# A change to a kernel

A Trainium2 kernel in Tile. Each change is traced through the code before it is run; then its result is given, and at the end why.

## The inputs

From the reference program:

~~~python
D_MODEL = 1024
BATCH = 1
SEQ = 128
DEPTH = 2
DEC_BATCH = 1
DEC_SEQ = 1024
PAST_LEN = 128
GRID_W = 64
HEAD_DIM = 64
NA_WIDTH = D_MODEL // 4
NA_HEADS = NA_WIDTH // HEAD_DIM
NA_WIN_R = 8
NA_WIN_C = 16
MLA_WIDTH = D_MODEL // 2
MLA_V = 64
MLA_HEADS = MLA_WIDTH // MLA_V
MLA_NOPE = 64
MLA_ROPE = 32
MLA_Q_RANK = 3 * D_MODEL // 8
MLA_KV_RANK = D_MODEL // 4
SGU_WIDTH = D_MODEL // 4
SGU_GROUPS = 4
SGU_CHUNK = 128
D_FF = 11 * D_MODEL // 4
CONV_W = 3
ROPE_THETA = 10000.0
EPS = 1e-6
Q_BLOCK = 128
NEG_INF = -1e30
NA_SCALE = HEAD_DIM ** -0.5
MLA_SCALE = (MLA_NOPE + MLA_ROPE) ** -0.5
PROJ_SIZES = (NA_WIDTH, NA_WIDTH, NA_WIDTH, MLA_Q_RANK, MLA_KV_RANK, MLA_ROPE, 2 * SGU_WIDTH)
IN_WIDTH = sum(PROJ_SIZES)
kernel_name = 'hybrid_na_mla_sgu_diffusion_step'
~~~

The reference program's inputs, by name, type and shape:

~~~text
x_prompt: float32 [1, 128, 1024]
x_sample: float32 [1, 1024, 1024]
cache_na_k: float32 [1, 2, 128, 4, 64]
cache_na_v: float32 [1, 2, 128, 4, 64]
cache_mla_ckv: float32 [1, 2, 128, 256]
cache_mla_krope: float32 [1, 2, 128, 32]
c: float32 [1, 1024]
c_ctx: float32 [1024]
w_mod: float32 [2, 1024, 6144]
b_mod: float32 [2, 6144]
g_mix: float32 [2, 1024]
w_in: float32 [2, 1024, 1952]
na_rpb: float32 [2, 4, 15, 31]
g_cq: float32 [2, 384]
w_uq: float32 [2, 384, 768]
g_ckv: float32 [2, 256]
w_ukv: float32 [2, 256, 1024]
g_sgu: float32 [2, 256]
w_sgu: float32 [2, 4, 128, 128]
b_sgu: float32 [2, 4, 128]
w_out: float32 [2, 1024, 1024]
g_ffn: float32 [2, 1024]
w_ffn_in: float32 [2, 1024, 5632]
ffn_conv_w: float32 [2, 3, 5632]
ffn_conv_b: float32 [2, 5632]
w_ffn_out: float32 [2, 2816, 1024]
g_final: float32 [1024]
~~~

## The kernel

This version passes the check below. Parts that the changes do not touch are left out, as marked.

~~~python
from contextlib import ExitStack
import numpy as np
import concourse.bass as bass
import concourse.tile as tile
from concourse import mybir
from concourse._compat import with_exitstack
F32 = mybir.dt.float32
F32R = mybir.dt.float32r
I32 = mybir.dt.int32
BF16 = mybir.dt.bfloat16
AF = mybir.ActivationFunctionType
ALU = mybir.AluOpType
# ... lines 13 to 15 left out
L = 2
D = 1024
T = 1152
G = 384
EPS = 1e-6
NEG = -1e30
NA_SCALE = 0.125
MLA_SCALE = float(np.float32(96.0) ** np.float32(-0.5))
FF = 22
# ... lines 25 to 31 stand in the diff
NS = 3
V_GM, V_GF, V_GCQ, V_GCKV, V_CB, V_CW, V_BM, V_GFIN = 0, 8, 16, 19, 21, 65, 197, 245
NVEC = 253
def wtiles(c):
# ... lines 36 to 49 left out
class WeightStream:
# ... lines 51 to 55 left out
        self.split = {}
    def _load(self, j):
        while len(self.loaded) <= j and len(self.loaded) < len(self.e):
            ap, n, kind = self.e[len(self.loaded)]
            raw = self.K.wr.tile([128, 1024], F32, tag="wraw", name="wraw")
            self.K.nc.sync.dma_start(out=raw[:, 0:n], in_=ap)
            self.loaded.append(raw)
# ... lines 63 to 73 left out
        self.split[j] = hl
    def next(self):
# ... lines 76 to 82 left out
        raw = self.loaded[j]
# ... lines 84 to 94 left out
    def h(self, k, g):
        return self._unit(g, k, 0)
    def l(self, k, g):
        return self._unit(g, k, 1)
class Wide:
    def __init__(self, hh, hl):
        self.hh, self.hl = hh, hl
    def h(self, k, g):
        return self.hh[k][:, g * G:(g + 1) * G]
    def l(self, k, g):
        return self.hl[k][:, g * G:(g + 1) * G]
class Kern:
    def __init__(self, ctx, tc, io):
        self.ctx, self.tc, self.nc, self.io = ctx, tc, tc.nc, io
        P = lambda name, bufs, **kw: ctx.enter_context(tc.tile_pool(name=name, bufs=bufs, **kw))
        self.cp = P("cst", 1)
# ... lines 111 to 117 left out
        self.st_p = P("st", 6)
        self.dp = P("dr", 1, space=DRAM)
# ... lines 120 to 122 left out
    def slot(self, name, dt=F32):
        return self.sp.tile([128, T], dt, tag="s", name=name)
    def tmp(self, name="tmp", dt=F32):
        return self.tmp_p.tile([128, 512], dt, tag="tmp", name=name)
    def sqt(self):
        return self.sq_p.tile([128, G], F32, tag="sq", name="sq")
    def st(self, name):
        return self.st_p.tile([128, 32], F32, tag="st", name=name)
# ... lines 131 to 137 stand in the diff
        last = len(order) - 1
        for i, k in enumerate(order):
            mm(ps, wh(k), xh(k), start=(i == 0), stop=False)
            mm(ps, wh(k), xl(k), start=False, stop=False)
# ... lines 142 to 149 stand in the diff
        self.imask = c[:, C_IM:C_IM + 10]
        self.ones = c[:, C_ON:C_ON + 3]
        self.zero = c[:, C_ON + 3:C_ON + 4]
        self.vec = [self.cp.tile([128, NVEC], F32, name=f"vec{l}") for l in range(L)]
        self.mod = [self.cp.tile([128, 48, 2], F32, name=f"mod{l}") for l in range(L)]
        self.mpart = self.cp.tile([128, 48, 2], F32, name="mpart")
        self.a1 = [self.cp.tile([128, 8, 2], F32, name=f"a1_{l}") for l in range(L)]
        self.a2 = [self.cp.tile([128, 8, 2], F32, name=f"a2_{l}") for l in range(L)]
        self.junk = self.cp.tile([128, 1024], BF16, name="junk")
# ... lines 159 to 165 stand in the diff
        for i in range(2):
            t = self.ptp.tile([128, 1024], F32, tag="pt", name="sc")
            nc.scalar.dma_start(out=t, in_=bass.AP(tensor=cc.tensor, offset=cc[i].offset, ap=[[0, 128], [1, 1024]]))
            nc.scalar.activation(out=t, in_=t, func=AF.Silu)
            self.sc.append(t)
    def mod_tile(self, l, t, conds=(0, 1), raw=None):
        nc = self.nc
        if raw is None:
            raw = self.wm.tile([128, 1024], F32, tag="wm", name="wm")
            nc.sync.dma_start(out=raw, in_=self.io["wmodT"][l, t])
        for c in conds:
            i = nc.vector.scalar_tensor_tensor(
                out=self.junk[:, 0:1024], in0=raw, scalar=1.0, in1=self.sc[c], op0=ALU.mult, op1=ALU.mult,
                accum_out=self.mpart[:, t, c:c + 1])
        return i
    def mod_finish(self, l, c0, c1, conds=(0, 1)):
# ... lines 182 to 191 left out
    def m(self, l, chunk, k, cond):
        return self.mod[l][:, 8 * chunk + k, cond:cond + 1]
    @staticmethod
    def segs(g):
        return [(0, 128, 1), (128, 384, 0)] if g == 0 else [(g * G, (g + 1) * G, 0)]
    def rsqrt(self, ps, n):
        nc = self.nc
        v, y, t = self.st("rv")[:, 0:n], self.st("ry")[:, 0:n], self.st("rt")[:, 0:n]
        nc.vector.tensor_scalar(out=v, in0=ps, scalar1=EPS, scalar2=None, op0=ALU.add)
        nc.vector.tensor_scalar(out=y.bitcast(I32), in0=v.bitcast(I32), scalar1=1, scalar2=None,
                                op0=ALU.logical_shift_right)
        nc.vector.tensor_scalar(out=y.bitcast(I32), in0=y.bitcast(I32), scalar1=-1.0,
                                scalar2=float(0x5F3759DF), op0=ALU.mult, op1=ALU.add)
        for _ in range(3):
            nc.vector.tensor_tensor(out=t, in0=y, in1=y, op=ALU.mult)
# ... lines 207 to 225 stand in the diff
            t = self.sqt()
            sq(t)
            (eng or nc.gpsimd).tensor_tensor(out=self.srcs[g][0], in0=self.srcs[g][0], in1=t, op=ALU.add)
    def stats(self, srcs, onecol, ps):
        for j in range(3):
            for i, s in enumerate(srcs):
                self.nc.tensor.matmul(ps[:, j:j + 1], s[:, j * 128:(j + 1) * 128], self.ones[:, onecol:onecol + 1],
                                      start=(i == 0), stop=(i == len(srcs) - 1))
    def bcast(self, ps, y):
# ... lines 235 to 245 stand in the diff
        return self.pT.tile([128, 512], F32, tag="T", name=name)
    def obank(self, name):
        return self.pO.tile([128, 512], F32, tag="O", name=name)
    def anybank(self, name):
        self.nb += 1
        return self.sbank(name) if self.nb % 2 else self.bank(name)
    def norm_group(self, x, l, a, shc, g, f, R=None):
# ... lines 253 to 269 stand in the diff
                 lambda k: f.h(k, g), lambda k: f.l(k, g), n, order)
    def xw(self, ps, f, t, W, w, n=8):
        o = slice((t % 3) * 128, (t % 3 + 1) * 128)
        self.mm3(ps, lambda k: f.h(k, t // 3)[:, o], lambda k: f.l(k, t // 3)[:, o],
                 lambda k: W[0](k), lambda k: W[1](k), n)
    def proj(self, W, f, n=8, w=128, order=(0, 1, 2)):
        for g in order:
            ps = self.bank("pj")[:, 0:G]
            self.wx(ps, W, f, g, n, w)
            yield g, slice(g * G, (g + 1) * G), ps
    def tok_weights(self, kper, w):
        his, los = [], []
        for k0 in range(0, 8, kper):
# ... lines 283 to 289 stand in the diff
        return f(his), f(los)
    def mixer(self, l, box):
        f, norm = box.pop()
        odram = self.dp.tile([4, 128, T], F32, name=f"odram{l}")
        mix = self.sgu(l, f, odram, (1, 2, 0) if l == 0 else (0, 1, 2), norm)
        norm = None
        cq, ckv, sums = self.latents(l, f)
        mix()
        mix = None
        self.lat_norm(l, cq, ckv, sums)
        sums = None
        mla = self.mla(l, cq, ckv)
        cq = ckv = None
        self.na(l, f, odram, mla)
        ob = mla["go"]()
        mla = None
        return self.out_proj(l, ob, odram)
    def sgu(self, l, f, odram, order, norm):
        nc, io = self.nc, self.io
        misc, tabk = self.slot("misc"), self.slot("tabk")
        nc.scalar.dma_start(out=misc[:, 0:512], in_=io["wsT"][l])
        bs = io["bs"]
        for h in range(2):
            nc.scalar.dma_start(
                out=misc[64 * h:64 * h + 64, 512:768].rearrange("p (a b) -> p a b", b=128),
                in_=bass.AP(tensor=bs.tensor, offset=bs[l, h].offset, ap=[[0, 64], [256, 2], [1, 128]]))
        gs = io["gsgu"]
        nc.scalar.dma_start(out=misc[:, 768:1024],
                            in_=bass.AP(tensor=gs.tensor, offset=gs[l].offset, ap=[[0, 128], [1, 256]]))
# ... lines 319 to 340 stand in the diff
            va = vg[t // 3][:, (t % 3) * 256:(t % 3) * 256 + 256]
            nc.scalar.activation(out=va, in_=ps[:, 0:256], func=AF.Gelu_apprx_tanh)
            sq = self.tmp("vsq")
            nc.scalar.activation(out=sq[:, 0:256], in_=va, func=AF.Square, accum_out=ss[:, t:t + 1])
            if t == 0:
                nc.vector.tensor_copy(self.krtok[:, 0, :], ps[:, 256:288])
                nc.gpsimd.dma_start(out=io["nkr"][l], in_=self.krtok[:, 0, :])
            else:
                r = self.tmp("kr")
                nc.vector.tensor_tensor(out=r[:, 0:64], in0=ps[:, 256:320], in1=tabk[:, (t - 1) * 64:t * 64],
# ... lines 351 to 357 stand in the diff
        def mix():
            oc = [self.slot("oc") for _ in range(2)]
            vt = lambda t: vg[t // 3][:, (t % 3) * 256:(t % 3) * 256 + 256]
# ... lines 361 to 382 stand in the diff
    def latents(self, l, f):
        nc = self.nc
        raws, sums = [], []
        for n in (3, 2):
            s = self.slot("ssum")
            for i in range(n):
                W, _ = self.W.next()
                r = self.slot("lat")
                for g, cs, ps in self.proj(W, f):
                    nc.vector.tensor_copy(r[:, cs], ps)
                    if i == 0:
                        nc.scalar.activation(out=s[:, cs], in_=r[:, cs], func=AF.Square)
                    else:
                        t = self.tmp("lsq")
                        nc.scalar.activation(out=t[:, 0:G], in_=r[:, cs], func=AF.Square)
# ... lines 398 to 404 stand in the diff
        nc, vec = self.nc, self.vec[l]
        for g in range(3):
            cs = slice(g * G, (g + 1) * G)
            for raws, onecol, gcol, bank in ((ckv, 2, V_GCKV, self.obank), (cq, 1, V_GCQ, self.sbank)):
                R = self.rstd([sums[onecol - 1][:, cs]], onecol, bank("R"))
                for k, r in enumerate(raws):
                    nc.vector.scalar_tensor_tensor(out=r[:, cs], in0=r[:, cs], scalar=vec[:, gcol + k:gcol + k + 1],
                                                   in1=R, op0=ALU.mult, op1=ALU.mult)
        for k in range(2):
            nc.sync.dma_start(out=self.io["nckv"][l, k], in_=ckv[k][:, 0:128])
    def emit_T(self, u, i):
# ... lines 416 to 418 left out
        Tt = self.bank("T")
        for b, (s, pc) in enumerate(blocks):
            nc.tensor.transpose(Tt[:, b * 128:(b + 1) * 128], u["P"][s][:, pc:pc + 128], self.I)
        if i % 2 == 0:
            u["pt"] = self.ptp.tile([128, 1024], F32, tag="pt", name="PT")
        PT = u["pt"][:, (i % 2) * 512:(i % 2) * 512 + n]
        (nc.scalar.copy if u["cp"][i] == "A" else nc.vector.tensor_copy)(PT, Tt[:, 0:n])
        u["PT"][i] = PT
    def emit_PV(self, u, i):
# ... lines 428 to 431 left out
        PT = u["PT"].pop(i)
        for w, c0, n, o0, grp in u["pv"][i]:
# ... lines 434 to 436 left out
    def emit_fin(self, u):
# ... lines 438 to 449 left out
        for s in range(2):
            cs = slice(s * 128, s * 128 + 128)
# ... lines 452 to 454 left out
    def run_units(self, units):
        prev = None
        for u in units + [None]:
# ... lines 458 to 467 left out
            if u:
                u["tot"] = [0, 0]
                for b in u["pv"]:
                    for *_, grp in b:
# ... lines 472 to 477 left out
            if prev:
                self.emit_fin(prev)
                for fn in prev.get("after", ()):
                    fn()
            prev = u
# ... lines 483 to 501 stand in the diff
        def head(h):
            i, hh = h // 2, h % 2
            ck = self.tmp("ck")
# ... lines 505 to 531 stand in the diff
            for j in range(2):
                ps = self.pT.tile([128, 512], F32, tag="T", name="bp")
                nc.tensor.matmul(ps[:, 0:448], self.Perm, Tr[:, j * 448:(j + 1) * 448], start=True, stop=True)
                nc.vector.tensor_tensor(out=BE[:, j * 448:(j + 1) * 448].rearrange("p (r c) -> p r c", c=64),
                                        in0=ps[:, 0:448].rearrange("p (r c) -> p r c", c=64),
                                        in1=self.cmask.unsqueeze(1).to_broadcast([128, 7, 64]), op=ALU.add)
            nc.gpsimd.memset(BI[:, 0:128], 0.0)
            nc.gpsimd.tensor_tensor(out=BI[:, 128:768].rearrange("p (r c) -> p r c", c=64),
                                    in0=BE[:, 128:768].rearrange("p (r c) -> p r c", c=64),
                                    in1=self.imask.unsqueeze(2).to_broadcast([128, 10, 64]), op=ALU.add)
            st["b", h] = (BE, BI)
        def S(h, j, u, s):
            QH, QL, KS = st[h]
# ... lines 545 to 547 left out
            nk = 5 if inner else 4
            p0, p1 = self.sbank("S"), self.sbank("S")
            base = KS[:, 0:1]
            c0 = 128 + a * 64
# ... lines 552 to 572 left out
            n = 128 + nk * 128
            nc.scalar.activation(out=P[:, 0:n], in_=P[:, 0:n], func=AF.Exp, bias=mx[:, i:i + 1], scale=-1.0,
                                 accum_out=u["sm"][:, s:s + 1])
            u["P"][s] = P
        head(0)
        bias(0)
        Wv = [self.W.next()[0] for _ in range(2)]
        Wv = [lambda k, p=p, Wv=Wv: Wv[k // 4][p][:, k % 4 * 256:k % 4 * 256 + 256] for p in range(2)]
        V = [self.slot("V") for _ in range(3)]
        vt = lambda kt: V[kt // 4][:, (kt % 4) * 256:(kt % 4) * 256 + 256]
        nc.scalar.dma_start(out=vt(0), in_=io["cav"][l])
        for t in range(9):
# ... lines 585 to 590 stand in the diff
        for i in range(2):
            for hh in range(2):
                h = 2 * i + hh
                for p in range(4):
                    ja, jb = 2 * p, 2 * p + 1
                    kv = lambda kt, h=h: vt(kt)[:, h * 64:(h + 1) * 64]
# ... lines 597 to 611 left out
                    u = {"S": Sf, "tb": tb, "pv": pv, "P": {}, "PT": {}, "cp": CP_NA,
                         "dma": odram[i][64 * hh:64 * hh + 64, 128 + 256 * p:384 + 256 * p]}
                    units.append(u)
        def ctx_half(i):
            ps = self.pT.tile([128, 512], F32, tag="T", name="cS")
            for hh in range(2):
                QH, QL, _ = st[2 * i + hh]
                for j, Q in enumerate((QH, QL)):
                    nc.tensor.matmul(ps[:, hh * 128:hh * 128 + 128], Q[:, 0:128], ksv[:, 2 * i + hh, :],
                                     start=(j == 0), stop=(j == 1))
            self.ctx_softmax(ps, 2, -1.0)
            self.ctx_pv(2, lambda j: vt(9)[:, (2 * i + j) * 64:(2 * i + j + 1) * 64])
            nc.sync.dma_start(out=odram[i][:, 0:128], in_=self.ctx_o[:, 0:128])
# ... lines 625 to 637 stand in the diff
        w = n * 128
        mx = self.st("cmx")
        v = lambda a: a.rearrange("p (h x) -> p h x", x=128)
        nc.vector.tensor_reduce(out=mx[:, 0:n], in_=v(ps[:, 0:w]), axis=AX.X, op=ALU.max if scale > 0 else ALU.min)
        P = self.slot("cP")
        nc.vector.tensor_tensor(out=v(P[:, 0:w]), in0=v(ps[:, 0:w]),
                                in1=mx[:, 0:n].unsqueeze(2).to_broadcast([128, n, 128]), op=ALU.subtract)
        nc.scalar.activation(out=P[:, 0:w], in_=P[:, 0:w], func=AF.Exp, scale=scale)
        sm = self.st("csm")
        nc.vector.tensor_reduce(out=sm[:, 0:n], in_=v(P[:, 0:w]), axis=AX.X, op=ALU.add)
        nc.vector.reciprocal(sm[:, 8:8 + n], sm[:, 0:n])
        self.cP, self.crr = P, sm[:, 8:8 + n]
    def ctx_pv(self, n, V):
# ... lines 651 to 653 left out
        Tt = self.bank("T")
        for j in range(n):
            nc.tensor.transpose(Tt[:, j * 128:j * 128 + 128], P[:, j * 128:j * 128 + 128], self.I)
        PT = self.tmp("cPT")
# ... lines 658 to 667 left out
    def mla(self, l, cq, ckv):
        nc, io = self.nc, self.io
        lo, hi = slice(0, 64), slice(64, 128)
        krow = (hi, lo)
        nrow = (lo, hi)
        m = {}
        def split_kv():
            C1 = m["C1"] = self.slot("C1")
            kvh = [self.slot("kvh", F32R) for _ in range(2)]
            kvl = [self.slot("kvl", F32R) for _ in range(2)]
            m["kvf"] = Wide(kvh, kvl)
            cc = self.tmp("cckv")
            nc.scalar.dma_start(out=cc[:, 0:256], in_=io["cckv"][l])
# ... lines 681 to 696 stand in the diff
            nc.scalar.dma_start(out=ckr[:, 0:128], in_=io["ckr"][l])
            for i in range(2):
                r = krow[i]
                self.hilo(kH[i][r, 0:128], kL[i][r, 0:128], ckr[r, 0:128], pool=True)
# ... lines 701 to 712 stand in the diff
                    a = 128
                o = slice(t0 * 128 + a, (t0 + n) * 128)
                for i in range(2):
                    r = krow[i]
                    self.hilo(kH[i][r, o], kL[i][r, o], Tt[r, a:n * 128])
        def vprep():
            C1 = m["C1"]
            W, raw = self.W.next()
            Vt = [self.slot("mV") for _ in range(5)]
            vt = m["vt"] = lambda kt: Vt[kt // 2][:, (kt % 2) * 512:(kt % 2) * 512 + 512]
            ps = self.bank("vo")
            for k in range(2):
                nc.tensor.matmul(ps, C1[:, k * 128:(k + 1) * 128], raw[:, k * 512:(k + 1) * 512], start=(k == 0),
                                 stop=(k == 1))
            nc.vector.tensor_copy(C1[:, 256:768], ps)
            for t in range(9):
                ps = self.bank("mv")
                self.xw(ps, m["kvf"], t, [lambda k, w=w: w[:, k * 512:(k + 1) * 512] for w in W], 512, 2)
# ... lines 731 to 737 stand in the diff
        lo, hi = slice(0, 64), slice(64, 128)
        krow = (hi, lo)
        nrow = (lo, hi)
        C1, C2, kvf, qf, kH, kL, vt = m["C1"], self.slot("C2"), m["kvf"], m["qf"], m["kH"], m["kL"], m["vt"]
# ... lines 742 to 751 left out
        def kprep(pr):
            W, raw = self.W.next()
            ps = self.pT.tile([128, 512], F32, tag="T", name="ko")
# ... lines 755 to 768 left out
        def qprep(h):
            W, _ = self.W.next()
            QH, QL = self.slot("mqh", F32R), self.slot("mql", F32R)
# ... lines 772 to 780 left out
        def S(h, j, u, s):
            if s == 0 and u.get("pre"):
                u["pre"]()
            QH, QL = qs[h]
# ... lines 785 to 788 left out
            for b in range(3):
                o = self.sbank("S")[:, 0:G]
                cs = slice(b * G, (b + 1) * G)
# ... lines 792 to 802 left out
            ps = self.pT.tile([128, 512], F32, tag="T", name="cS")
# ... lines 804 to 809 left out
        units = []
# ... lines 811 to 843 left out
    def out_proj(self, l, ob, odram):
        nc, io = self.nc, self.io
# ... lines 846 to 854 left out
        order = [0, 1, 6, 7, 2, 3, 4, 5]
        for k in order:
            oh[k], ol[k] = self.slot("oh", F32R), self.slot("ol", F32R)
            self.hilo(oh[k], ol[k], o[k])
            o[k] = None
        for i in range(4):
            ob[i] = None
        x = []
        for k in range(8):
# ... lines 864 to 870 stand in the diff
            self.wx(p, W, of, g, order=order)
            self.resid(x[m], p, l, 2, m, g)
            self.sq_add(m, x[m], g)
            while todo and todo[0][0] <= m and todo[0][1] <= g:
                todo.pop(0)[2]()
        todo = []
        for m in range(6):
            W, _ = self.W.next()
            for g in range(3):
                blk(m, W, g)
        W6, W7 = self.W.next()[0], self.W.next()[0]
# ... lines 882 to 889 left out
        for c0, c1, cond in self.segs(g):
# ... lines 891 to 893 left out
    def conv(self, l, ps, prev, ft, acc, g):
        nc, vec = self.nc, self.vec[l]
        w = lambda i: vec[:, V_CW + 44 * i + ft:V_CW + 44 * i + ft + 1]
        c = g * G
        nc.scalar.activation(out=acc[:, c:c + G], in_=ps[:, 0:G], func=AF.Identity, scale=w(1),
                             bias=vec[:, V_CB + ft:V_CB + ft + 1])
# ... lines 900 to 908 left out
    def ffn(self, l, x, box):
# ... lines 910 to 913 left out
        mt = 0
        acts = {}
        for op in SCHED:
            if op[0] == "in":
                i = op[1]
                Ws, accs, last = [None] * 2, [None] * 2, [None] * 2
# ... lines 920 to 933 left out
                ah, al = self.slot("ah", F32R), self.slot("al", F32R)
# ... lines 935 to 946 left out
            per, _ = wtiles(ci)
            af = Wide(*zip(*[acts.pop(f0 + k) for k in range(n)]))
            def blk(m, g, Ws):
                ps = self.anybank("o")
                un = lambda p: lambda k: Ws[(m * n + k) // per][p][:, (m * n + k) % per * 128:((m * n + k) % per + 1) * 128]
                self.mm3(ps[:, 0:G], un(0), un(1), lambda k: af.h(k, g), lambda k: af.l(k, g), n)
                self.resid(x[m], ps, l, 5, m, g)
            Ws = []
            if ci < LAST:
                for m in range(8):
                    if (m + 1) * n > len(Ws) * per:
                        Ws.append(self.W.next()[0])
                    for g in range(3):
                        blk(m, g, Ws)
            else:
# ... lines 962 to 968 stand in the diff
                    else:
                        self.final_group(x, g)
                for g in range(3):
                    for m in range(8):
                        blk(m, g, Ws)
                        self.sq_add(m, x[m], g)
# ... lines 975 to 982 left out
    def final_group(self, x, g):
        nc = self.nc
        R = self.rstd(self.srcs.pop(g), 0, self.obank("R"))
        cs = slice(g * G, (g + 1) * G)
# ... lines 987 to 993 left out
    def weights(self):
        io = self.io
# ... lines 996 to 998 left out
        for l in range(L):
# ... lines 1000 to 1015 left out
            for op in SCHED:
# ... lines 1017 to 1019 left out
                per, nt = wtiles(op[1])
# ... lines 1021 to 1026 left out
    def mod_some(self, l, n):
        for _ in range(n):
            if self.mt < 48:
                r = self.slot("wmraw")[:, 0:1024]
                self.nc.sync.dma_start(out=r, in_=self.io["wmodT"][l, self.mt])
                self.mod_tile(l, self.mt, raw=r)
                self.mt += 1
                if self.mt == 48:
                    self.mod_finish(l, 2, 6)
    def run(self):
        nc, io = self.nc, self.io
        self.nb = 0
        self.constants()
        self.W = WeightStream(self, self.weights())
# ... lines 1041 to 1049 stand in the diff
                ps = self.sbank("ccb")
                cs = slice(j * 512, (j + 1) * 512)
                nc.tensor.matmul(ps, self.I[0:1, 0:1].to_broadcast([1, 128]), row[c][0:1, cs], start=True, stop=True)
                nc.scalar.activation(out=self.sc[c][:, cs], in_=ps, func=AF.Silu)
        row = None
        x = [self.slot("x") for _ in range(8)]
        def load_x(g):
# ... lines 1057 to 1110 stand in the diff
            x, f = self.mixer(l, f)
            f = self.ffn(l, x, f)
@with_exitstack
def hybrid_step(ctx, tc, io):
# ... lines 1115 to 1126 left out
def _ktiles(w):
    K, N = w.shape
# ... lines 1129 to 1131 left out
def _layout(a):
# ... lines 1133 to 1145 left out
    for l in range(L):
        w = a["w_in"][l]
        qa, ka, va, cq, ckv, kr, u, v = [w[:, o[i]:o[i + 1]] for i in range(8)]
# ... lines 1149 to 1153 left out
    wuq, wk, wvv, wo, wfi, wfo = [], [], [], [], [], []
    for l in range(L):
# ... lines 1156 to 1160 left out
        kv = a["w_ukv"][l].reshape(256, 8, 128)
# ... lines 1162 to 1169 left out
        for ci, n in enumerate(CHUNKS):
            per, nt = wtiles(ci)
# ... lines 1172 to 1180 left out
    kr = a["cache_mla_krope"][0].transpose(0, 2, 1)
# ... lines 1182 to 1186 left out
    cst = np.zeros((128, NCST), np.float32)
# ... lines 1188 to 1195 left out
    ri = np.arange(10)
# ... lines 1197 to 1210 left out
def kernel(**inputs):
# ... lines 1212 to 1215 left out
    io = {k: nc.dram_tensor(k, v.shape, F32, kind="ExternalInput").ap() for k, v in arrays.items()}
    for k, s in _OUTS.items():
        io[k] = nc.dram_tensor(k, s, F32, kind="ExternalOutput").ap()
# ... lines 1219 to 1222 left out
    nk = r["nk"].reshape(L, 4, 64, 128).transpose(0, 3, 1, 2)
# ... lines 1224 to 1231 left out
~~~

## The check

Each version is built for the chip and then run in the instruction-level simulator with its race detector on. The run must end, and the outputs must be finite and agree with the reference within bounds. A version can fail by a data race, a semaphore race, a deadlock, NaN or inf, wrong values, a read of memory that it has not written, or a refusal by the build. The simulator fills memory that was never written with NaN and refuses most reads of bytes that still belong to an earlier tile. Tile gives a tile its slot at its first write; tiles of one tag take their slots in the order in which the code first writes them, while other ready work may be reordered; a deadlock over slots is found when the kernel is built. The race detector takes semaphore waits and drains, with what follows from them, as order. Queue order serves between TensorE's matmuls and transposes, except in the row-tile case below; on another engine it does not order a compute instruction's write after an earlier compute instruction's read, whatever the distance. It also counts as data races, when nothing orders them, two engines on one PSUM bank and 32-partition quadrant, reads included; two matmuls from different row tiles of one tiling mode into one bank and quadrant; and two Pool instructions in which different Q7 cores both read or both write the same 16 partitions, the cores being counted from each operand's start partition. A wait on an engine's compute instruction covers its earlier compute instructions. Most reads of SBUF or PSUM bytes last written under another tensor's name are refused, padding included.

## Change 1, to the kernel above

~~~diff
--- before.py
+++ after.py
@@ -25,7 +25,9 @@
 CHUNKS = [2, 2, 3, 3, 3, 3, 3, 3]
 LAST = len(CHUNKS) - 1
 AHEAD = 1
-SH_ACT, LO_DVE = (0, 2, 4, 6), (3,)
+KN = dict(twp=False, wj=2, vj=(0, 0, 9), rk=1, sd={}, wk=4, ri=0, se=lambda nc, k, n: nc.gpsimd if k == 4 else nc.vector, xat=3, mv=[1] * 9, ml=2, mq=2, mva=1, early={}, kvp=(1, 1), qp=(1, 1, 1),
+          after={0: "h1 b1", 1: "kv", 2: "q", 4: "h2 b2", 7: "c0 d0 d1", 8: "h3 b3 kk", 9: "kr", 12: "v", 14: "begin", 15: "c1"})
+LO_DVE = (0, 2, 4, 6)
 CP_NA, CP_MLA = "AVA", "AAAAA"
 C_I, C_P, C_CM, C_IM, C_ON = 0, 128, 256, 320, 330
 NCST = 334
@@ -131,7 +133,9 @@
     def hilo(self, hi, lo, src, pool=False):
         self.nc.scalar.copy(hi, src)
         e = self.nc.gpsimd if pool else self.nc.vector
-        e.tensor_tensor(out=lo, in0=src, in1=hi.bitcast(F32), op=ALU.subtract)
+        i = e.tensor_tensor(out=lo, in0=src, in1=hi.bitcast(F32), op=ALU.subtract)
+        if pool:
+            self.last_pool = i
     def mm3(self, ps, wh, wl, xh, xl, n, order=None):
         order = order or list(range(n))
         mm = self.nc.tensor.matmul
@@ -142,8 +146,7 @@
             mm(ps, wl(k), xh(k), start=False, stop=(i == last))
     def constants(self):
         nc, io = self.nc, self.io
-        c = self.cp.tile([128, NCST], F32, name="cst")
-        nc.sync.dma_start(out=c, in_=io["cst"])
+        c = self.cst = self.cp.tile([128, NCST], F32, name="cst")
         self.I = c[:, C_I:C_I + 128]
         self.Perm = c[:, C_P:C_P + 128]
         self.cmask = c[:, C_CM:C_CM + 64]
@@ -159,7 +162,7 @@
         self.krtok = self.cp.tile([128, 9, 32], F32, name="krtok")
     def constants2(self):
         for l in range(L):
-            self.nc.scalar.dma_start(out=self.vec[l], in_=self.io["vecs"][l])
+            self.nc.sync.dma_start(out=self.vec[l], in_=self.io["vecs"][l])
     def load_cond(self):
         nc, cc = self.nc, self.io["cc"]
         self.sc = []
@@ -207,19 +210,21 @@
             nc.vector.scalar_tensor_tensor(out=t, in0=t, scalar=-0.5, in1=v, op0=ALU.mult, op1=ALU.mult)
             self.last_rs = nc.vector.scalar_tensor_tensor(out=y, in0=t, scalar=1.5, in1=y, op0=ALU.add, op1=ALU.mult)
         return y
-    def sq_begin(self, late=None):
-        self.sumsq, self.late, self.srcs = self.slot("sumsq"), late, {}
-        self.sqx = self.slot("sqx") if late is not None else None
+    def sq_begin(self, direct):
+        self.sumsq, self.direct, self.srcs = self.slot("sumsq"), direct, {}
+        self.sqn, self.sqx = 0, None
     def sq_add(self, k, x, g, eng=None):
         nc = self.nc
         cs = slice(g * G, (g + 1) * G)
         sq = lambda o: nc.scalar.activation(out=o, in_=x[:, cs], func=AF.Square)
-        direct = (5, 6, 7) if g == self.late else ()
         if k == 0:
             self.srcs[g] = [self.sumsq[:, cs]]
             sq(self.srcs[g][0])
-        elif k in direct:
-            o = self.sqx[:, (k - 5) * G:(k - 4) * G]
+        elif k in self.direct.get(g, ()):
+            if self.sqn % 3 == 0:
+                self.sqx = self.slot("sqx")
+            o = self.sqx[:, self.sqn % 3 * G:self.sqn % 3 * G + G]
+            self.sqn += 1
             sq(o)
             self.srcs[g].append(o)
         else:
@@ -235,11 +240,12 @@
         for i in range(3):
             self.nc.tensor.matmul(ps[:, i * 128:(i + 1) * 128], y[:, i:i + 1].to_broadcast([128, 128]),
                                   self.I, start=True, stop=True)
-    def rstd(self, srcs, onecol, bank):
+    def rstd(self, srcs, onecol, bank, bcast=True):
         self.stats(srcs, onecol, bank[:, 384:387])
         y = self.rsqrt(bank[:, 384:387], 3)
-        self.bcast(bank, y)
-        return bank[:, 0:G]
+        if bcast:
+            self.bcast(bank, y)
+        return bank[:, 0:G] if bcast else (bank, y)
     def sbank(self, name):
         return self.pS.tile([128, 512], F32, tag="S", name=name)
     def bank(self, name):
@@ -253,17 +259,24 @@
         nc = self.nc
         R = self.rstd(self.srcs.pop(g), 0, self.obank("R")) if R is None else R
         for k in range(8):
-            t = self.tmp("nt")
+            t = self.tmp("nt")[:, 0:G]
+            hi, lo = f.h(k, g), f.l(k, g)
+            fused = k in LO_DVE
+            if not fused:
+                i = nc.vector.tensor_tensor(out=t, in0=x[k][:, g * G:(g + 1) * G], in1=R, op=ALU.mult)
             for c0, c1, cond in self.segs(g):
                 o = slice(c0 - g * G, c1 - g * G)
-                i = nc.vector.scalar_tensor_tensor(out=t[:, o], in0=x[k][:, c0:c1], scalar=a[:, k, cond:cond + 1],
-                                                   in1=R[:, o], op0=ALU.mult, op1=ALU.mult)
-                sh = self.m(l, shc, k, cond)
-                if k in SH_ACT:
-                    nc.scalar.activation(out=t[:, o], in_=t[:, o], func=AF.Identity, bias=sh)
+                al, sh = a[:, k, cond:cond + 1], self.m(l, shc, k, cond)
+                if fused:
+                    nc.vector.scalar_tensor_tensor(out=t[:, o], in0=x[k][:, c0:c1], scalar=al, in1=R[:, o],
+                                                   op0=ALU.mult, op1=ALU.mult)
+                    nc.scalar.activation(out=hi[:, o], in_=t[:, o], func=AF.Identity, bias=sh)
+                    i = nc.vector.scalar_tensor_tensor(out=lo[:, o], in0=t[:, o], scalar=sh, in1=hi[:, o].bitcast(F32),
+                                                       op0=ALU.add, op1=ALU.subtract)
                 else:
-                    i = nc.vector.tensor_scalar(out=t[:, o], in0=t[:, o], scalar1=sh, scalar2=None, op0=ALU.add)
-            self.hilo(f.h(k, g), f.l(k, g), t[:, 0:G], pool=k not in LO_DVE)
+                    nc.scalar.activation(out=t[:, o], in_=t[:, o], func=AF.Identity, bias=sh, scale=al)
+            if not fused:
+                self.hilo(hi, lo, t, pool=True)
         self.last_norm = i
     def wx(self, ps, W, f, g, n=8, w=128, w0=0, order=None):
         self.mm3(ps, lambda k: W[0][:, w0 + k * w:w0 + (k + 1) * w], lambda k: W[1][:, w0 + k * w:w0 + (k + 1) * w],
@@ -283,7 +296,7 @@
             n = (min(8, k0 + kper) - k0) * w
             _, raw = self.W.next()
             hi, lo = self.slot("twh", F32R), self.slot("twl", F32R)
-            self.hilo(hi[:, 0:n], lo[:, 0:n], raw[:, 0:n], pool=True)
+            self.hilo(hi[:, 0:n], lo[:, 0:n], raw[:, 0:n], pool=KN["twp"])
             his.append(hi)
             los.append(lo)
         f = lambda a: lambda k: a[k // kper][:, (k % kper) * w:(k % kper + 1) * w]
@@ -319,22 +332,9 @@
         nc.scalar.dma_start(out=tabk[:, 0:512], in_=io["tabk"])
         u = [self.slot("u") for _ in range(2)]
         Ws = [self.W.next()[0] for _ in range(2)]
-        for j, g in enumerate(order):
-            if norm:
-                norm(g)
-            if j == 2:
-                W = self.tok_weights(3, 320)
-            for i in range(2):
-                ps = self.anybank("pj")[:, 0:G]
-                self.wx(ps, Ws[i], f, g)
-                nc.scalar.activation(out=u[i][:, g * G:(g + 1) * G], in_=ps, func=AF.Gelu_apprx_tanh)
-        norm = None
-        if l == 0:
-            with self.tc.issue_after(self.last_norm.ins):
-                self.mod_some(0, 2)
         vg = [self.slot("vg") for _ in range(3)]
         ss = self.st("ss")
-        for i in range(9):
+        def vtile(i):
             t = order[i // 3] * 3 + i % 3
             ps = self.bank("pv")
             self.xw(ps[:, 0:320], f, t, W, 320)
@@ -351,7 +351,23 @@
                                         op=ALU.mult)
                 nc.gpsimd.tensor_tensor(out=self.krtok[:, t, :], in0=r[:, 0:32], in1=r[:, 32:64], op=ALU.add)
             if l == 0:
-                self.mod_some(0, 2)
+                if i >= 0:
+                  with self.tc.issue_after(self.last_norm.ins):
+                    self.mod_some(0, KN["mv"][i])
+        nv = 0
+        for j, g in enumerate(order):
+            if j == KN["wj"]:
+                W = self.tok_weights(3, 320)
+            for i in range(2):
+                if norm:
+                    norm(g, i)
+                ps = self.anybank("pj")[:, 0:G]
+                self.wx(ps, Ws[i], f, g)
+                nc.scalar.activation(out=u[i][:, g * G:(g + 1) * G], in_=ps, func=AF.Gelu_apprx_tanh)
+            while nv < KN["vj"][j]:
+                vtile(nv)
+                nv += 1
+        norm = None
         sm = self.st("sm")
         nc.vector.tensor_scalar(out=sm[:, 0:9], in0=ss[:, 0:9], scalar1=1.0 / 256, scalar2=None, op0=ALU.mult)
         y = self.rsqrt(sm[:, 0:9], 9)
@@ -361,22 +377,20 @@
             for t in range(9):
                 nc.vector.scalar_tensor_tensor(out=vt(t), in0=vt(t), scalar=y[:, t:t + 1], in1=misc[:, 768:1024],
                                                op0=ALU.mult, op1=ALU.mult)
-            for t0 in range(0, 9, 2):
-                n = min(2, 9 - t0)
+            for t0 in range(0, 9, 3):
                 for gp in range(2):
                     ps = self.bank("mx")
-                    for t in range(t0, t0 + n):
-                        nc.tensor.matmul(ps[:, (t - t0) * 256:(t - t0) * 256 + 256], vt(t)[:, gp * 128:gp * 128 + 128],
-                                         misc[:, gp * 256:gp * 256 + 256], start=True, stop=True)
+                    for t in range(t0, t0 + 3):
+                        for h in range(2):
+                            c = gp * 128 + h * 64
+                            nc.tensor.matmul(ps[64 * h:64 * h + 64, (t - t0) * 128:(t - t0) * 128 + 128], vt(t)[:, c:c + 64],
+                                             misc[:, 2 * c:2 * c + 128], start=True, stop=True)
                     mt = self.tmp("mt")
-                    for h in range(2):
-                        rows = slice(64 * h, 64 * h + 64)
-                        src = ps[rows, 0:n * 256].rearrange("p (t h x) -> p t h x", h=2, x=128)[:, :, h, :]
-                        b = misc[rows, 512 + gp * 128:512 + gp * 128 + 128].unsqueeze(1).to_broadcast([64, n, 128])
-                        nc.vector.tensor_tensor(out=mt[rows, 0:n * 128].rearrange("p (t x) -> p t x", x=128), in0=src, in1=b,
-                                                op=ALU.add)
-                    cs = slice(t0 * 128, (t0 + n) * 128)
-                    nc.gpsimd.tensor_tensor(out=oc[gp][:, cs], in0=mt[:, 0:n * 128], in1=u[gp][:, cs], op=ALU.mult)
+                    b = misc[:, 512 + gp * 128:512 + gp * 128 + 128].unsqueeze(1).to_broadcast([128, 3, 128])
+                    r3 = lambda a: a[:, 0:G].rearrange("p (t x) -> p t x", x=128)
+                    nc.vector.tensor_tensor(out=r3(mt), in0=r3(ps), in1=b, op=ALU.add)
+                    cs = slice(t0 * 128, (t0 + 3) * 128)
+                    nc.gpsimd.tensor_tensor(out=oc[gp][:, cs], in0=mt[:, 0:G], in1=u[gp][:, cs], op=ALU.mult)
             for gp in range(2):
                 nc.sync.dma_start(out=odram[2 + gp], in_=oc[gp])
         return mix
@@ -398,7 +412,7 @@
                         nc.gpsimd.tensor_tensor(out=s[:, cs], in0=s[:, cs], in1=t[:, 0:G], op=ALU.add)
                 raws.append(r)
                 if l == 0:
-                    self.mod_some(0, 3)
+                    self.mod_some(0, KN["ml"])
             sums.append(s)
         return raws[:3], raws[3:], sums
     def lat_norm(self, l, cq, ckv, sums):
@@ -483,19 +497,30 @@
     def na(self, l, f, odram, mla):
         nc, io = self.nc, self.io
         units = []
-        raw = {}
+        qk = {nm: self.dp.tile([4, 128, T], F32R, name=f"{nm}dram{l}") for nm in "qk"}
         for nm in ("q", "k"):
             for i in range(2):
                 W, _ = self.W.next()
-                r = raw[nm, i] = self.slot(nm + "raw")
+                H, Lo = self.slot("qkh", F32R), self.slot("qkl", F32R)
                 for g, cs, ps in self.proj(W, f):
                     if nm == "k":
-                        nc.vector.tensor_copy(r[:, cs], ps)
+                        if g == 0:
+                            t = self.tmp("nk")
+                            nc.scalar.copy(t[:, 0:128], ps[:, 0:128])
+                            nc.sync.dma_start(out=io["nk"][l, i], in_=t[:, 0:128])
+                        self.hilo(H[:, cs], Lo[:, cs], ps)
                     else:
-                        nc.scalar.mul(r[:, cs], ps, -NA_SCALE)
-                if nm == "k":
-                    nc.sync.dma_start(out=io["nk"][l, i], in_=r[:, 0:128])
-        r = None
+                        nc.scalar.mul(H[:, cs], ps, -NA_SCALE)
+                        nc.vector.scalar_tensor_tensor(out=Lo[:, cs], in0=ps, scalar=-NA_SCALE, in1=H[:, cs].bitcast(F32),
+                                                       op0=ALU.mult, op1=ALU.subtract)
+                for p, t in enumerate((H, Lo)):
+                    nc.sync.dma_start(out=qk[nm][2 * i + p], in_=t)
+                if l == 0:
+                    self.mod_some(0, KN["mq"])
+                if (nm, i) in KN["early"]:
+                    for z in KN["early"][nm, i]:
+                        mla[z]()
+        H = Lo = t = None
         kso = self.slot("kso", F32R)
         ksv = kso[:, 0:512].rearrange("p (h x) -> p h x", x=128)
         st = {}
@@ -505,27 +530,23 @@
             nc.scalar.dma_start(out=ck[:, 0:128], in_=io["cak"][l, i])
             rows = slice(64 * hh, 64 * hh + 64)
             QH, QL, KS = self.slot("QH", F32R), self.slot("QL", F32R), self.slot("KS", F32R)
-            q, k = raw["q", i][rows, :], raw["k", i][rows, :]
-            if hh:
-                raw["q", i] = raw["k", i] = None
-            for o in (0, 64):
-                nc.scalar.copy(QH[o:o + 64, :], q)
-            for o in (0, 64):
-                e = nc.gpsimd if o else nc.vector
-                e.tensor_tensor(out=QL[o:o + 64, :], in0=q, in1=QH[64 * hh:64 * hh + 64, :].bitcast(F32),
-                                op=ALU.subtract)
             other = slice(64 - 64 * hh, 128 - 64 * hh)
-            for dst_h, dst_l, src in ((KS[rows, 128:T], KS[other, 128:T], k[:, 128:T]),
-                                      (KS[rows, 0:128], KS[other, 0:128], ck[rows, 0:128]),
-                                      (ksv[rows, h, :], ksv[other, h, :], k[:, 0:128])):
-                nc.scalar.copy(dst_h, src)
-                nc.gpsimd.tensor_tensor(out=dst_l, in0=src, in1=dst_h.bitcast(F32), op=ALU.subtract)
+            for p, Q in enumerate((QH, QL)):
+                for o in (rows, other):
+                    nc.scalar.dma_start(out=Q[o, :], in_=qk["q"][2 * i + p, rows, :])
+            for p, o in enumerate((rows, other)):
+                nc.scalar.dma_start(out=KS[o, 128:T], in_=qk["k"][2 * i + p, rows, 128:T])
+                nc.scalar.dma_start(out=ksv[o, h, :], in_=qk["k"][2 * i + p, rows, 0:128])
+            nc.scalar.copy(KS[rows, 0:128], ck[rows, 0:128])
+            nc.gpsimd.tensor_tensor(out=KS[other, 0:128], in0=ck[rows, 0:128], in1=KS[rows, 0:128].bitcast(F32),
+                                    op=ALU.subtract)
             st[h] = (QH, QL, KS)
         def bias(h):
             Tr = self.wm.tile([128, 1024], F32, tag="wm", name="Tr")
             rp = io["rpbp"]
-            for half in range(2):
-                nc.gpsimd.dma_start(
+            with self.tc.issue_after(self.last_pool.ins):
+              for half in range(2):
+                  nc.gpsimd.dma_start(
                     out=Tr[64 * half:64 * half + 64, 0:896].rearrange("p (r c) -> p r c", c=64),
                     in_=bass.AP(tensor=rp.tensor, offset=rp[l, h, 1 - half].offset, ap=[[1, 64], [127, 14], [1, 64]]))
             BE, BI = self.slot("BE"), self.slot("BI")
@@ -585,6 +606,8 @@
             ps = self.bank("pva")[:, 0:256]
             self.xw(ps, f, t, Wv, 256)
             nc.scalar.copy(vt(t or 9), ps)
+            if l == 0:
+                self.mod_some(0, KN["mva"])
             if t == 0:
                 nc.sync.dma_start(out=io["nv"][l], in_=vt(9))
         f = Wv = None
@@ -625,13 +648,11 @@
         def drop(h):
             st.pop(h)
             st.pop(("b", h))
-        after = {0: [lambda: head(1), lambda: bias(1)], 1: [mla["kv"]], 2: [mla["q"]], 3: [],
-                 4: [lambda: head(2), lambda: bias(2)],
-                 7: [lambda: ctx_half(0), lambda: drop(0), lambda: drop(1)], 8: [lambda: head(3), lambda: bias(3)],
-                 9: [mla["kr"]], 12: [mla["v"]], 14: [mla["begin"]],
-                 15: [lambda: ctx_half(1)]}
-        for i, a in after.items():
-            units[i]["after"] = a
+        fn = {"h1": lambda: head(1), "h2": lambda: head(2), "h3": lambda: head(3), "b1": lambda: bias(1),
+              "b2": lambda: bias(2), "b3": lambda: bias(3), "c0": lambda: ctx_half(0), "c1": lambda: ctx_half(1),
+              "d0": lambda: drop(0), "d1": lambda: drop(1), **mla, "begin": mla["begin"]}
+        for i, a in KN["after"].items():
+            units[i]["after"] = [fn[z] for z in a.split()]
         self.run_units(units)
     def ctx_softmax(self, ps, n, scale):
         nc = self.nc
@@ -681,16 +702,21 @@
             for k in range(2):
                 self.hilo(kvh[k][:, 0:128], kvl[k][:, 0:128], cc[:, k * 128:(k + 1) * 128], pool=True)
                 nc.scalar.copy(C1[:, k * 128:(k + 1) * 128], ckv[k][:, 0:128])
-                self.hilo(kvh[k][:, 128:T], kvl[k][:, 128:T], ckv[k][:, 128:T], pool=True)
+                self.hilo(kvh[k][:, 128:T], kvl[k][:, 128:T], ckv[k][:, 128:T], pool=KN["kvp"][k])
                 ckv[k] = None
         def split_q():
             qh = [self.slot("cqh", F32R) for _ in range(3)]
             ql = [self.slot("cql", F32R) for _ in range(3)]
             m["qf"] = Wide(qh, ql)
             for k in range(3):
-                self.hilo(qh[k], ql[k], cq[k], pool=True)
+                self.hilo(qh[k], ql[k], cq[k], pool=KN["qp"][k])
                 cq[k] = None
+        def rope_copy():
+            kk = m["kk"] = self.slot("kk")
+            nc.gpsimd.tensor_copy(kk.rearrange("p (t a b) -> p t a b", a=4, b=32),
+                                  self.krtok.unsqueeze(2).to_broadcast([128, 9, 4, 32]))
         def rope_k():
+            kk = m.pop("kk")
             kH = m["kH"] = [self.slot("kH", F32R) for _ in range(2)]
             kL = m["kL"] = [self.slot("kL", F32R) for _ in range(2)]
             ckr = self.tmp("ckr")
@@ -701,12 +727,9 @@
             for t0 in range(0, 9, 4):
                 n = min(4, 9 - t0)
                 Tt = self.bank("krT")
-                kk = self.tmp("kk")
                 for t in range(t0, t0 + n):
                     o = (t - t0) * 128
-                    nc.gpsimd.tensor_copy(kk[:, o:o + 128].rearrange("p (a b) -> p a b", b=32),
-                                          self.krtok[:, t, :].unsqueeze(1).to_broadcast([128, 4, 32]))
-                    nc.tensor.transpose(Tt[:, o:o + 128], kk[:, o:o + 128], self.I)
+                    nc.tensor.transpose(Tt[:, o:o + 128], kk[:, t * 128:t * 128 + 128], self.I)
                 a = 0
                 if t0 == 0:
                     nc.vector.tensor_copy(m["C1"][:, 768:896], Tt[:, 0:128])
@@ -731,7 +754,7 @@
                 nc.scalar.copy(vt(t), ps)
         def begin():
             d["go"] = self.mla_run(l, m)
-        d = {"kv": split_kv, "q": split_q, "kr": rope_k, "v": vprep, "begin": begin}
+        d = {"kk": rope_copy, "kv": split_kv, "q": split_q, "kr": rope_k, "v": vprep, "begin": begin}
         return d
     def mla_run(self, l, m):
         nc, io = self.nc, self.io
@@ -864,7 +887,7 @@
             t = self.slot("x")
             nc.scalar.dma_start(out=t, in_=(io["xT"][k] if l == 0 else self.xdram[k]))
             x.append(t)
-        self.sq_begin(2)
+        self.sq_begin({2: (5, 6, 7)})
         of = Wide(oh, ol)
         def blk(m, W, g):
             p = self.anybank("wo")[:, 0:G]
@@ -962,7 +985,7 @@
                 f = None
                 Ws = [self.W.next()[0] for _ in range(wtiles(ci)[1])]
                 out = Feat(self)
-                self.sq_begin(2)
+                self.sq_begin({2: (5, 6, 7)})
                 def fin(g):
                     if l + 1 < L:
                         self.norm_group(x, l + 1, self.a1[l + 1], 0, g, out)
@@ -1041,9 +1064,7 @@
         row = self.slot("ccrow"), self.slot("ccrow")
         for c in range(2):
             nc.sync.dma_start(out=row[c][0:1, 0:1024], in_=io["cc"][c:c + 1, :])
-        ct = self.st("ct")
-        nc.sync.dma_start(out=ct[:, 0:16], in_=io["ccT"])
-        nc.scalar.activation(out=ct[:, 16:32], in_=ct[:, 0:16], func=AF.Silu)
+        nc.sync.dma_start(out=self.cst, in_=io["cst"])
         self.sc = [self.ptp.tile([128, 1024], F32, tag="pt", name="sc") for _ in range(2)]
         for c in range(2):
             for j in range(2):
@@ -1057,54 +1078,65 @@
             for k in range(8):
                 cs = slice(g * G, (g + 1) * G)
                 nc.sync.dma_start(out=x[k][:, cs], in_=io["xT"][k, :, cs])
-        load_x(1)
-        self.constants2()
-        self.sq_begin()
-        for k in range(8):
-            self.sq_add(k, x[k], 1, nc.vector)
         raws = []
         for t in range(8):
             r = self.slot("wmraw")[:, 0:1024]
             nc.sync.dma_start(out=r, in_=io["wmodT"][0, t])
             raws.append(r)
-        R = {1: self.rstd(self.srcs.pop(1), 0, self.bank("R"))}
-        pm = [self.sbank("pm") for _ in range(2)]
+            if t == KN["xat"]:
+                load_x(1)
+        ct = self.st("ct")
+        nc.sync.dma_start(out=ct[:, 0:16], in_=io["ccT"])
+        nc.scalar.activation(out=ct[:, 16:32], in_=ct[:, 0:16], func=AF.Silu)
+        self.sq_begin(KN["sd"])
+        for c in range(2):
+            for t in range(8):
+                last = self.mod_tile(0, t, (c,), raw=raws[t])
+        raws = None
         for k in range(8):
-            if k == 4:
-                self.W._load(1)
+            self.sq_add(k, x[k], 1)
+        pm = self.sbank("pm")
+        q4 = [slice(32 * j, 32 * j + 2) for j in range(4)]
+        for k in range(8):
             r = self.slot("wmraw")[:, 0:1024]
             nc.sync.dma_start(out=r, in_=io["wsc"][k])
-            for j in range(2):
-                nc.tensor.matmul(pm[j][0:2, :], ct[:, 16 + 2 * k:18 + 2 * k], r[:, j * 512:(j + 1) * 512],
+            for j in range(4):
+                nc.tensor.matmul(pm[q4[j], 0:256], ct[:, 16 + 2 * k:18 + 2 * k], r[:, j * 256:(j + 1) * 256],
                                  start=(k == 0), stop=(k == 7))
-        with self.tc.issue_after(self.last_rs.ins):
-            for t in range(8):
-                last = self.mod_tile(0, t, raw=raws[t])
-        raws = None
+            if k == KN["rk"]:
+                R1, y = self.rstd(self.srcs.pop(1), 0, self.bank("R"), False)
+            if k == KN["wk"]:
+                self.W._load(1)
+        self.constants2()
+        self.bcast(R1, y)
+        R = {1: R1[:, 0:G]}
+        load_x(2)
+        load_x(0)
         pt = self.obank("pmT")
-        for j in range(2):
-            row = self.tmp("mrow")
-            nc.scalar.copy(row[0:2, :], pm[j][0:2, :])
-            for i in range(4):
-                nc.tensor.transpose(pt[:, 8 * j + 2 * i:8 * j + 2 * i + 2], row[0:2, i * 128:(i + 1) * 128],
-                                    self.I[0:2, 0:2])
+        row = self.tmp("mrow")
+        for j in range(4):
+            nc.scalar.copy(row[q4[j], 0:256], pm[q4[j], 0:256])
+            for i in range(2):
+                nc.tensor.transpose(pt[:, 4 * j + 2 * i:4 * j + 2 * i + 2], row[q4[j], i * 128:(i + 1) * 128],
+                                    self.I[q4[j], q4[j]])
         with self.tc.issue_after(last.ins):
             nc.vector.tensor_copy(self.mpart[:, 8:16, :].rearrange("p a b -> p (a b)"), pt[:, 0:16])
         self.mod_finish(0, 0, 2)
-        load_x(2)
-        load_x(0)
         self.mt = 16
         self.xdram = self.dp.tile([8, 128, T], F32, name="xdram")
         f = Feat(self)
         xs = {g: x for g in range(3)}
         x = None
-        def norm0(g, f=f):
-            x = xs.pop(g)
-            self.norm_group(x, 0, self.a1[0], 0, g, f, R.pop(g))
-            if g:
+        def norm0(g, i, f=f):
+            if i == 0:
+                x = xs.pop(g)
+                self.norm_group(x, 0, self.a1[0], 0, g, f, R.pop(g))
+                if g:
+                    n = {1: 2, 2: 0}[g]
+                    for k in range(8):
+                        self.sq_add(k, x[k], n, KN["se"](nc, k, n))
+            if i == KN["ri"] and g:
                 n = {1: 2, 2: 0}[g]
-                for k in range(8):
-                    self.sq_add(k, x[k], n, nc.vector)
                 R[n] = self.rstd(self.srcs.pop(n), 0, self.bank("R"))
         f = [(f, norm0)]
         for l in range(L):
~~~

### Trace

1. The hunks, in order.
- Constants: a `KN` table replaces `SH_ACT`; `LO_DVE` becomes (0, 2, 4, 6).
- `hilo` records `last_pool`; the `cst` load moves into `run`; `vecs` load on the sync queue.
- `sq_begin` and `sq_add` take a dict of direct terms; `sqx` slots come on demand.
- `rstd` may skip its broadcast; `norm_group` gets a fused path.
- `sgu`: `vtile` becomes a function, and the mix writes two 64-row halves of one bank.
- `latents` and the V loop change their `mod_some` counts.
- `na`: q and k are split straight from PSUM into `H`, `Lo` (tag "s", F32R), stored to new DRAM tiles `qk`, and reloaded into `QH`, `QL`, `KS`, `ksv`.
- `bias` gets `issue_after`; the `after` table is built from strings; `rope_copy` fills a slot `kk`.
- `run`: cond loads are reordered, `pm` is one bank with four quadrants, and four `mrow` pieces are transposed into `pt`.

2. Is `cst` written before use? `nc.sync.dma_start(out=self.cst, in_=io["cst"])` stands before the `ccb` matmul that reads `self.I[0:1, 0:1]` and before `stats` reads `self.ones`. The views in `constants` only slice. That closes it.

3. Is `vecs` in place? `constants2()` comes after the `wsc` loop but before `mod_finish(0, 0, 2)` and `norm_group`. The earlier `rstd(..., False)` needs only `ones`. Closed.

4. Does the fused norm compute the same values? For k = 0 `t` holds x·a·R, `hi` = round(t + sh) through Identity with a bias, and `lo` = (t + sh) − hi. For k = 1 `t` = x·R, then Identity with `scale=al, bias=sh`, then `hilo` on Pool. For k = 7 the last `i` is a VectorE `tensor_tensor`, so `last_norm` is always bound. For g = 0, `segs` gives (0,128,1) and (128,384,0), and each slice is covered. The only PSUM input is `R`, one per VectorE instruction, which is allowed.

5. Does `vtile` cover all nine tiles? `vj=(0, 0, 9)`: at j = 0 and 1 no call, at j = 2 nv runs 0 to 8. By then `norm` has run for all three groups. `tok_weights` at j = 2 takes the stream after the two `Ws`, as before. `norm(g, i)` gets two arguments; layer 1's box comes from left-out lines of `ffn`, so that call cannot be settled here.

6. The mix writes `ps[64 * h:64 * h + 64, ...]` with a K = 128 stationary of 64 columns. The halves are column tiles, with disjoint quadrants of one bank. Three tiles times 128 columns give 384 floats, within 512. `misc[:, 2 * c:2 * c + 128]` with c = 0, 64, 128, 192 starts at 0, 128, 256, 384, the four blocks of `wsT`. The bias view has 64-row halves already. Values agree.

7. `pm`: each of four outputs is `pm[q4[j], 0:256]`, at partitions 0, 32, 64, 96, two rows each, K = 128. Does `start=(k == 0)` of j = 1 wipe j = 0? The zero region is the bank times the quadrants written, and the four quadrants differ. The groups survive k = 1 to 7. They are column tiles, which may share a bank.

8. The transposes after it: `nc.tensor.transpose(pt[:, 4 * j + 2 * i:...], row[q4[j], ...], self.I[q4[j], q4[j]])`. For j = 0 the input starts at partition 0, for j = 1 at 32, for j = 3 at 96, with K = 2: four row tiles. All eight outputs cover 128 partitions of one bank, `pt`. What orders j = 1 after j = 0? Transpose j = 1 waits for the ScalarE copy of its own rows; that copy writes partitions 32 and 33, which the j = 0 transposes do not read, so no printed dependence links it to their completion. The old code used partitions 0:2 for every transpose. The Trainium skill's PSUM page says different row tiles may not access one bank at the same time and that software must keep them apart. This is a race finding, for the simulator stage.

9. Now the new q/k path. `qk = {nm: self.dp.tile([4, 128, T], F32R, ...)}`; `H, Lo` are `self.slot(..., F32R)`. The store is `nc.sync.dma_start(out=qk[nm][2 * i + p], in_=t)`, the destination being float32r. First trip: nm = "q", i = 0, p = 0 writes `qk["q"][0]`; the last, nm = "k", i = 1, p = 1, writes `qk["k"][3]`. All four DRAM blocks are filled before `head(0)` reads, so coverage is complete.

10. Is the DMA itself legal on that queue? Source and destination carry the same dtype, so at first sight it is a plain copy. The Trainium skill's DMA page says otherwise: a float32r source is read as float32, so a float32r destination always counts as a cast, and a cast during DMA is allowed only from GpSimd, enforced when the kernel is built. `nc.sync` is HWDGE. The reloads, `nc.scalar.dma_start(out=Q[o, :], in_=qk["q"][...])` and those of `KS` and `ksv`, are HWDGE into float32r tiles as well. No `bitcast(F32)` stands on any of these operands. Printed older loads, such as `wraw` and `ck`, go into F32 tiles, and older code produced `QH` by `nc.scalar.copy`, so they do not exercise this.

11. Remaining places. `ctx_half` reads `ksv` as before. `rope_copy` is queued at unit 8 and `rope_k` pops `kk` at unit 9, after it. `bias(0)` reads `last_pool`, set by an earlier `hilo` with `pool=True`. The `fn` table holds every name in `after`, `begin` included.

12. Weighing: two faults stand. The float32r copies meet the builder's rule at the first `nc.sync` store, on every schedule and before any simulation. The row-tile race in `pt` would be met only if the build went through. The forecast is a refusal by the build, with the bank race as the next likely outcome.

Verdict before the run: the build refuses it (chance of passing: 14 in 100).

### Result

The version was refused by the build.

~~~text
ValueError: only gpsimd can initiate dmas that cast (dtypes that differ, or float32r to float32r), but attempted to cast in_=AP(tensor=Tile(name='qkh_1795', shape=VecI64([128, 1152]), dtype=dt.float32r, base_partition=0, manual_sbuf_range=None, manual_base_name=None, donated_from=None), offset=0, ap=[[1152, 128], [1, 1152]], const_val=None, runtime_checks=(), dep_tracking_offset=None) to out=AP(tensor=Tile(name='qdram0_1788', shape=VecI64([4, 128, 1152]), dtype=dt.float32r, base_partition=0, manual_sbuf_range=None, manual_base_name=None, donated_from=None), offset=0, ap=[[1152, 128], [1, 1152]], const_val=None, runtime_checks=(), dep_tracking_offset=None)
  line 1148, in hybrid_step: k.run()
  line 1143, in run: x, f = self.mixer(l, f)
  line 316, in mixer: self.na(l, f, odram, mla)
  line 517, in na: nc.sync.dma_start(out=qk[nm][2 * i + p], in_=t)
~~~

## Trying a fix

Step 10 found the printed fault: `qkh_1795` into `qdram0_1788`, both float32r, at line 517 on `nc.sync`. The four reloads in `head` slip alike. Step 8's `pt` fault, hidden behind it, is mended too: four row tiles become one. This repair uses uncast stores and reloads that GpSimd may cast.

~~~diff
--- before.py
+++ after.py
@@ -498,5 +498,5 @@
         nc, io = self.nc, self.io
         units = []
-        qk = {nm: self.dp.tile([4, 128, T], F32R, name=f"{nm}dram{l}") for nm in "qk"}
+        qk = {nm: self.dp.tile([4, 128, T], F32, name=f"{nm}dram{l}") for nm in "qk"}
         for nm in ("q", "k"):
             for i in range(2):
@@ -515,5 +515,5 @@
                                                        op0=ALU.mult, op1=ALU.subtract)
                 for p, t in enumerate((H, Lo)):
-                    nc.sync.dma_start(out=qk[nm][2 * i + p], in_=t)
+                    nc.sync.dma_start(out=qk[nm][2 * i + p], in_=t.bitcast(F32))
                 if l == 0:
                     self.mod_some(0, KN["mq"])
@@ -534,8 +534,8 @@
             for p, Q in enumerate((QH, QL)):
                 for o in (rows, other):
-                    nc.scalar.dma_start(out=Q[o, :], in_=qk["q"][2 * i + p, rows, :])
+                    nc.gpsimd.dma_start(out=Q[o, :], in_=qk["q"][2 * i + p, rows, :])
             for p, o in enumerate((rows, other)):
-                nc.scalar.dma_start(out=KS[o, 128:T], in_=qk["k"][2 * i + p, rows, 128:T])
-                nc.scalar.dma_start(out=ksv[o, h, :], in_=qk["k"][2 * i + p, rows, 0:128])
+                nc.gpsimd.dma_start(out=KS[o, 128:T], in_=qk["k"][2 * i + p, rows, 128:T])
+                nc.gpsimd.dma_start(out=ksv[o, h, :], in_=qk["k"][2 * i + p, rows, 0:128])
             nc.scalar.copy(KS[rows, 0:128], ck[rows, 0:128])
             nc.gpsimd.tensor_tensor(out=KS[other, 0:128], in0=ck[rows, 0:128], in1=KS[rows, 0:128].bitcast(F32),
@@ -1114,10 +1114,12 @@
         load_x(0)
         pt = self.obank("pmT")
-        row = self.tmp("mrow")
         for j in range(4):
-            nc.scalar.copy(row[q4[j], 0:256], pm[q4[j], 0:256])
+            if j % 2 == 0:
+                row = self.tmp("mrow")
+            c = j % 2 * 256
+            nc.scalar.copy(row[0:2, c:c + 256], pm[q4[j], 0:256])
             for i in range(2):
-                nc.tensor.transpose(pt[:, 4 * j + 2 * i:4 * j + 2 * i + 2], row[q4[j], i * 128:(i + 1) * 128],
-                                    self.I[q4[j], q4[j]])
+                nc.tensor.transpose(pt[:, 4 * j + 2 * i:4 * j + 2 * i + 2], row[0:2, c + i * 128:c + (i + 1) * 128],
+                                    self.I[0:2, 0:2])
         with self.tc.issue_after(last.ins):
             nc.vector.tensor_copy(self.mpart[:, 8:16, :].rearrange("p a b -> p (a b)"), pt[:, 0:16])
~~~

The stores become float32 on both sides; the reloads convert to float32r on GpSimd, so matmul operands keep a float32r producer and already rounded values. All `pt` transposes now start at partition 0, with two `mrow` tiles as before the change. Remaining risks are the slot order of `H`, `Lo` and `kk`, which rests on left-out pool sizes, and the unseen call of `norm` in layer 1. A pass is somewhat likelier than not. Chance of passing: 60 in 100.

The patched version passed the check.

The run confirms that this version builds and passes the check; it was not run on a chip. The patch cures the fault, and gives up issuing the reloads from the scalar queue. "The four reloads in `head`" is false: three printed statements make eight transfers per call of `head`. No run tested the `pt` hunk alone, so the hazard it answers is neither proven nor refuted.

## Why change 1 failed

The rule that decides the case is the builder's, and the Trainium skill's DMA page gives the reason: a float32r source is read as float32, so a float32r destination always casts, and only GpSimd may start such a transfer. Before the change `qraw` and `kraw` were F32 tiles in SBUF, and `QH`, `QL` and `KS` were filled by compute instructions, so no DMA on these lines had a float32r side.

On a chip. The build refuses this version, so no program exists and nothing reaches a chip.

The trace in hindsight. Step 10 decided it, from the float32r rule and the queue; step 12 places the refusal at the first `nc.sync` store. The result leaves step 8 unsettled, since the build stopped first, and its row-tile hazard on `pt` was never run alone. The patched version no longer has it, because `row[0:2, ...]` and `self.I[0:2, 0:2]` put every transpose in the same row tile.

To carry over. When a change stages float32r tiles through DMA on the sync or scalar queue, check the dtype of both sides: equal float32r dtypes still count as a cast, which only gpsimd may start.
